# A change to a kernel

A Trainium2 kernel in raw Bass. Each change is traced through the code before it is run; then its result is given, and at the end why.

## The inputs

From the reference program:

~~~python
D_MODEL = 1024
BATCH = 1
SEQ = 512
DEPTH = 1
CHUNK = 64
D_MIX = D_MODEL
D_LRU = D_MIX // 2
LRU_BLOCKS = 8
LRU_BLOCK = D_LRU // LRU_BLOCKS
CONV_WIDTH = 4
LRU_C = 8.0
GLA_HEADS = 4
GLA_DV = (D_MIX - D_LRU) // GLA_HEADS
GLA_DK = GLA_DV // 2
GLA_K = GLA_HEADS * GLA_DK
GLA_V = GLA_HEADS * GLA_DV
GATE_RANK = 16
GATE_TAU = 16.0
D_FF = ((8 * D_MODEL // 3 + 255) // 256) * 256
EPS = 1e-6
SPLIT_SIZES = (D_LRU, D_LRU, GLA_K, GLA_K, GLA_V, GLA_V, GATE_RANK)
P_IN = sum(SPLIT_SIZES)
SPLIT_IDX = tuple(int(v) for v in np.cumsum(SPLIT_SIZES)[:-1])
DEPTH_2 = 2
N_A_LAYERS = DEPTH_2 // 2
N_B_LAYERS = DEPTH_2 - N_A_LAYERS
RMS_EPS = 1e-6
RET_HEADS = 4
RET_QK_DIM = D_MODEL // RET_HEADS
RET_V_DIM = 2 * D_MODEL // RET_HEADS
RET_CHUNK = 128
RET_IN = 2 * RET_HEADS * RET_QK_DIM + 2 * RET_HEADS * RET_V_DIM
FFN_HIDDEN = ((8 * D_MODEL + 3 * 256 - 1) // (3 * 256)) * 256
NSA_HEADS = 16
NSA_GROUPS = 4
NSA_REP = NSA_HEADS // NSA_GROUPS
NSA_HEAD_DIM = 64
def setup_inputs(seed=0):
    out = dict(first_inputs(seed))
    for name, value in second_inputs(seed + 1).items():
        if name != "x":
            out[name + "_2"] = value
    return out
def setup_inputs(seed=0):
    import zlib
    import numpy as np
    out = dict(_drawn_inputs(seed))
    spreads = {}
    factors = {'lru_ba': 8.0, 'lru_bi': 8.0}
    for name, (base, spread) in spreads.items():
        noise = np.random.default_rng([zlib.crc32(name.encode()), seed]).standard_normal(out[name].shape)
        drawn = base * np.exp(spread * noise) if base else spread * noise
        out[name] = __import__('jax').numpy.asarray(drawn.astype(out[name].dtype))
    for name, factor in factors.items():
        out[name] = (out[name] * factor).astype(out[name].dtype)
    return out
~~~

## The kernel

This version passes the check below. Parts that the changes do not touch are left out, as marked.

~~~python
from contextlib import ExitStack
import math
import concourse.bass as bass
import numpy as np
from concourse import mybir
F32 = mybir.dt.float32
F32R = mybir.dt.float32r
ACT = mybir.ActivationFunctionType
ALU = mybir.AluOpType
AX_X = mybir.AxisListType.X
S = 512
EPS = 1e-6
NEG = -1.0e30
GUARD = -1.0e20
TINY = 1.1754943508222875e-38
RAW_SLOTS = 3
W_SLOTS = 3
# ... lines 18 to 33 left out
class Plan:
    def __init__(self):
        self.units, self.first, self.bank, self._turn = [], {}, {}, 0
    def turn(self):
# ... lines 38 to 40 left out
    def tile(self, name, m, bank=None):
        kt = K_TILES[name]
        self.first[name, m] = len(self.units)
        self.bank[name, m] = self.turn() if bank is None else bank
        for k in range(0, kt, 8):
            self.units.append((name, m, k * 128, min(8, kt - k) * 128))
# ... lines 47 to 85 left out
        p.tile("nsa_t", m)
    for m in range(2, 8):
        p.tile("nsa_t", m, bank=7)
    for m in range(8):
        p.tile("nsa_out", m)
# ... lines 91 to 94 left out
        self.sem, self.count, self.value, self.known = sem, 0, {}, False
    def counted(self):
        self.count, self.known = 0, True
    def did(self, *keys):
        self.count += 1
        for key in keys:
            self.value[key] = self.count
        return self.sem
    def at(self, key):
        return self.sem, self.value[key] if self.known else 1
# ... lines 105 to 107 left out
def build(nc, D, out):
    p = plan()
    n_units = len(p.units)
    with ExitStack() as ctx:
        def sem(name):
            return ctx.enter_context(nc.semaphore(name))
        def sb(name, shape, dt=F32, stack=ctx):
            return stack.enter_context(nc.sbuf_tensor(name, shape, dt))
        XT = sb("XT", [128, 8, S])
        AH = sb("AH", [128, 8, S], F32R)
        AL = sb("AL", [128, 8, S], F32R)
        RAW = [sb(f"RAW{i}", [128, 1024]) for i in range(RAW_SLOTS)]
        WH = [sb(f"WH{i}", [128, 1024], F32R) for i in range(W_SLOTS)]
        WL = [sb(f"WL{i}", [128, 1024], F32R) for i in range(W_SLOTS)]
        ident = sb("ident", [128, 128])
        ones = sb("ones", [128, 1])
        RS = sb("RS", [128, S])
        ACC = sb("ACC", [128, S])
        SQ = [sb(f"SQ{i}", [128, S]) for i in range(2)]
        T = [sb(f"T{i}", [128, S]) for i in range(4)]
        vec = sb("vec", [128, NVEC])
        small = sb("small", [128, 64])
# ... lines 130 to 134 left out
        BANK = [ctx.enter_context(nc.psum_tensor(f"bank{i}", [128, 512], F32)) for i in range(8)]
# ... lines 136 to 174 left out
        with ExitStack() as ar:
            TT = [sb(f"TT{i}", [128, 4, S], stack=ar) for i in range(2)]
            KHH = sb("KHH", [128, 8, S], F32R, ar)
            KLL = sb("KLL", [128, 8, S], F32R, ar)
            VS = sb("VS", [128, 4, 512], stack=ar)
# ... lines 180 to 186 stand in the diff
                W1 = sb("W1", [128, 16, 256], stack=ac)
# ... lines 188 to 200 stand in the diff
            M[3] = sb("MF3", [128, 8, S], stack=ar)
            HH[3] = sb("HH3", [128, 22, S], F32R, ar)
            HLO[3] = sb("HLO3", [128, 22, S], F32R, ar)
        s_const = sem("s_const")
# ... lines 205 to 208 left out
        s_tt = [sem(f"s_tt{i}") for i in range(2)]
        signals = []
        def signal(name):
            signals.append(Signal(sem(name)))
            return signals[-1]
        matmul = signal("matmul")
        w_high, x_high, squared, rooted = (signal(n) for n in ("w_high", "x_high", "squared", "rooted"))
# ... lines 216 to 228 stand in the diff
            at = VEC_AT[name] + i
            return vec[:, at:at + n]
        lam = V("lru_lambda", 0, 4)
        ab, ee, sden, ss, s2, pol, mx = (small[:, 4 * i:4 * i + 4] for i in range(7))
        cneg, cpos = small[:, 28:32], small[:, 32:36]
        eps = small[:, 63:64]
        gain2, once, twice, both = small[:, 36:44], small[:, 44:48], small[:, 48:52], small[:, 52:56]
        ZT, msk = T[0], T[3]
        SUM2, SQ2 = T[0], (T[2], T[1])
# ... lines 238 to 248 stand in the diff
                weights(e, f)
            for f in range(3, 8):
                e.dma_start(XT[:, f, :], D["xT"][:, f * S:(f + 1) * S]).then_inc(s_x[f], 16)
            for u in range(3, n_units):
                e.wait_ge(*w_high.at(u - RAW_SLOTS))
                e.wait_ge(*w_low.at(u - RAW_SLOTS))
                weights(e, u)
            for f in range(8):
                e.wait_ge(*stream.at(("out", f)))
                e.dma_start(out[f], XT[:, f, :]).then_inc(s_out, 16)
            e.wait_ge(s_out, 128)
        def weights(e, u):
# ... lines 261 to 263 left out
        def pool_program(e):
            e.memset(bd[:, :, :], 0.0).then_inc(zeroed.did("bd"))
            e.wait_ge(*zeroed.at("bd"))
            for i, name in enumerate(("lru_wa", "lru_wi")):
                for half in range(2):
                    rows = slice(64 * half, 64 * half + 64)
                    e.dma_start(bd[rows, 4 * i:4 * i + 4, rows],
                                D[name].rearrange("(f a) i j -> a i f j", a=2)[half]).then_inc(s_bd, 16)
# ... lines 272 to 278 left out
            for h in range(1, 4):
                e.wait_ge(*free_v.at(("scores", h - 1, 3)))
# ... lines 281 to 284 left out
            e.wait_ge(s_scr, 16)
            e.wait_ge(*stream.at(("kv", 7)))
            bias_table(e, 0)
            bias_table(e, 1)
# ... lines 289 to 295 stand in the diff
            e.dma_start(TT[g % 2][:, :, :], src).then_inc(s_tt[g % 2], 16)
        def tensor_program(e):
            tenant = {}
            def enter(b, key):
                if tenant.get(b) is not None:
                    e.wait_ge(*freed(tenant[b]))
                tenant[b] = key
            def part(name, m, kk, x, ready=None, passes=(0, 1, 2)):
                kt, k, u = K_TILES[name], kk % 8, p.first[name, m] + kk // 8
                b, w, sl = p.bank[name, m], u % W_SLOTS, slice(k * 128, (k + 1) * 128)
                for n in passes:
                    if n == 0:
                        if kk == 0:
                            enter(b, (name, m))
                        if k == 0:
                            e.wait_ge(*w_high.at(u))
                        if ready:
                            e.wait_ge(*ready[0](kk))
                    elif n == 1 and ready:
                        e.wait_ge(*ready[1](kk))
# ... lines 316 to 322 stand in the diff
                    elif n == 2 and k == 7:
                        t.then_inc(matmul.did(("unit", u)))
            def tile(name, m, x, ready=None):
                for kk in range(K_TILES[name]):
                    part(name, m, kk, x, ready)
            def tile_by_pass(name, m, x):
                for n in range(3):
                    for kk in range(8):
                        part(name, m, kk, x, passes=(n,))
            def three(name, ms, x, ready, after=None):
                for kk in range(8):
                    for m in ms:
                        part(name, m, kk, x, ready if m == ms[0] else None)
                    if after:
                        after(kk)
            def three_skewed(name, ms, x, ready, after):
                for kk, n in sorted(((kk, n) for kk in range(8) for n in range(3)),
                                    key=lambda q: (q[0] + 2 * q[1], q)):
# ... lines 341 to 343 left out
            def tokens(name, c, x):
                key = (name, c)
                for q in range(4):
                    u = p.first[key] + q
                    w = u % W_SLOTS
                    for tt in range(4):
# ... lines 350 to 352 left out
                        for k in range(2):
                            kk, sl = 2 * q + k, slice(k * 512, (k + 1) * 512)
                            for n in range(3):
# ... lines 356 to 359 left out
                                wt, xx = (WH[w], x[0]) if n == 0 else (WH[w], x[1]) if n == 1 else (WL[w], x[0])
# ... lines 361 to 417 left out
            def split_of(st):
                return lambda kk: x_high.at((st, kk)), lambda kk: x_low.at((st, kk))
# ... lines 420 to 453 left out
            def gla_update():
                for pr in range(2):
                    e.wait_ge(*free_a.at(("kt", pr)))
                    for c in range(8):
                        tt, row = c // 2, 64 * (c % 2)
# ... lines 459 to 520 left out
            def ffn(n, st, squares):
# ... lines 522 to 526 left out
                X = (HH[n], HLO[n])
# ... lines 528 to 581 left out
            X = (RH, RL)
# ... lines 583 to 595 left out
            def hidden(i):
                for ht in range(2):
                    enter(4 + ht, ("hidden", i, ht))
                    if ht == 0:
                        e.wait_ge(s_w1, 16 * (i + 1))
                        e.wait_ge(*kv_v.at(("x2", i)))
# ... lines 602 to 605 left out
            def compressed(i):
# ... lines 607 to 610 left out
                e.wait_ge(*free_a.at(("hidden", i, 1)))
# ... lines 612 to 619 left out
                t.then_inc(matmul.did(("cmp", i)))
            hidden(0)
            compressed(0)
            q_split = split_of("q")
            tile("nsa_t", 8, A, q_split)
            hidden(1)
            compressed(1)
            tile("nsa_t", 0, A)
            enter(6, "gates")
            e.wait_ge(*kv_a.at("sigmoid"))
            for tt in range(4):
# ... lines 631 to 708 stand in the diff
            row_sums("end3")
            spread("end3", rstok)
        def scalar_program(e):
            prepared = [0]
            def ahead(u):
                while prepared[0] <= min(u, n_units - 1):
# ... lines 715 to 720 left out
                    e.activation(WH[v % W_SLOTS][:, 0:n], RAW[v % RAW_SLOTS][:, 0:n], ACT.Copy).then_inc(w_high.did(v))
            def before(name, m):
                ahead(p.first[name, m] + LOOK)
# ... lines 724 to 726 left out
            def high(st, f, gain):
                e.activation(AH[:, f, :], XT[:, f, :], ACT.Copy, scale=V(gain, f)).then_inc(x_high.did((st, f)))
            def square_for_pair(st, f):
# ... lines 730 to 734 left out
                e.activation(SQ[f % 2][:, :], XT[:, f, :], ACT.Square).then_inc(squared.did((st, f)))
            def square_for_sum(st, f, src, *more):
                if f > 2:
                    e.wait_ge(*added.at((st, f - 2)))
                e.activation(SQ[f % 2][:, :] if f else ACC[:, :], src, ACT.Square).then_inc(
                    squared.did((st, f)), *more)
            def root(st, src, n, count, after):
                e.wait_ge(*after)
                e.activation(rtok[:, 0:n], src[:, 0:n], ACT.Sqrt, bias=eps, scale=1.0 / count).then_inc(
# ... lines 744 to 811 left out
            for f in range(2):
                e.wait_ge(*gla_v.at(("bc", f)))
                e.activation(DG[:, f, :], BC[:, f, :].rearrange("p (c t) -> p c t", t=64)[:, :, 63], ACT.Exp,
                             scale=1.0 / 16).then_inc(gla_a.did(("decay", f)))
# ... lines 816 to 827 left out
            for tt in range(4):
# ... lines 829 to 831 left out
                e.activation(VG[:, tt, :], BANK[p.bank["w_in_v", 0, tt]][:, :], ACT.Copy,
                             scale=rstok[:, tt:tt + 1]).then_inc(free_a.did(("w_in_v", 0, tt)))
# ... lines 834 to 937 left out
            for f in range(8):
# ... lines 939 to 945 left out
                e.activation(SQ2[f % 2][:, :] if f else SUM2[:, :], XT[:, f, :], ACT.Square,
                             scale=V("final_norm", f)).then_inc(squared.did(("gained", f)))
# ... lines 948 to 953 left out
            for h in range(4):
# ... lines 955 to 957 left out
                for tt in range(4):
# ... lines 959 to 961 left out
                    e.activation(VR[:, tt, :], BANK[p.bank["ret_v", h, tt]][:, :], ACT.Copy,
                                 scale=rstok[:, tt:tt + 1]).then_inc(free_a.did(("ret_v", h, tt)))
# ... lines 964 to 998 left out
            def halves(own_key, t, half, own, other, *waits):
                rows, rest = slice(64 * half, 64 * half + 64), slice(64 - 64 * half, 128 - 64 * half)
                if other is None:
                    e.activation(own[rows], t[rows], ACT.Copy).then_inc(kv_a.did(own_key))
                    return
                e.activation(own[rows], t[rows], ACT.Copy).then_inc(kv_a.did((own_key, "own")))
                e.activation(other[rest], t[rows], ACT.Copy).then_inc(kv_a.did(own_key))
# ... lines 1006 to 1012 left out
            for tt in range(4):
                e.wait_ge(*matmul.at(("kv_v", 0, tt)))
                e.activation(VS[:, tt, :], BANK[p.bank["kv_v", 0, tt]][:, :], ACT.Copy,
                             scale=rstok[:, tt:tt + 1]).then_inc(free_a.did(("kv_v", 0, tt)))
            for f in range(8):
                high("q", f, "mix_pre1")
            def hidden_act(i):
                for ht in range(2):
                    e.wait_ge(*matmul.at(("hidden", i, ht)))
                    if i == 1 and ht == 0:
                        e.wait_ge(*matmul.at(("cmp", 0)))
                    e.activation(HC[:, ht, :], BANK[4 + ht][:, 0:124], ACT.Silu).then_inc(
                        free_a.did(("hidden", i, ht)))
            hidden_act(0)
            e.wait_ge(*matmul.at(("cmp", 0)))
            e.wait_ge(*set_v.at("kc"))
            e.activation(KCH[:, :, 0:31], BANK[6][:, 0:128].rearrange("p (g n) -> p g n", g=4)[:, :, 0:31],
                         ACT.Copy).then_inc(kv_a.did("kc"))
            before("nsa_t", 8)
            e.wait_ge(*free_v.at(("nsa_t", 8)))
            e.activation(T[3][0:48, :], T[3][0:48, :], ACT.Sigmoid).then_inc(kv_a.did("sigmoid"))
            hidden_act(1)
            def query_high(n):
# ... lines 1036 to 1075 stand in the diff
                if f > 2:
                    before("nsa_out", f)
                branch_out("nsa_out", "nsa_out", "nsa", f)
            opening_ahead("ffn3_in")
            from_bank4("nsa_out")
# ... lines 1081 to 1089 left out
        def vector_program(e):
            prepared = [0]
            def ahead(u):
                while prepared[0] <= min(u, n_units - 1):
# ... lines 1094 to 1097 left out
                    e.tensor_tensor(WL[w][:, 0:n], RAW[r][:, 0:n], WH[w][:, 0:n], ALU.subtract).then_inc(w_low.did(v))
            def before(name, m):
                ahead(p.first[name, m] + LOOK)
# ... lines 1101 to 1108 left out
            def low(st, f, gain):
                e.wait_ge(*x_high.at((st, f)))
                e.scalar_tensor_tensor(AL[:, f, :], XT[:, f, :], V(gain, f), AH[:, f, :], ALU.mult,
                                       ALU.subtract).then_inc(x_low.did((st, f)))
# ... lines 1113 to 1269 left out
            def gla_states():
                for c in range(8):
                    for pr in range(2):
                        src = BANK[4 + 2 * pr + c % 2][:, (c // 2) * 128:(c // 2) * 128 + 128]
                        keys = (("state", pr, c),) if c < 6 else (("state", pr, c), ("update", pr, c % 2))
# ... lines 1275 to 1385 left out
            def post_norm(st, key, post, to):
                def scale(f):
# ... lines 1388 to 1437 left out
                e.tensor_tensor(T[2][:, :], b1[:, :], CS[:, 1, :], ALU.mult).then_inc(ret_v.did((what, h, "even")))
# ... lines 1439 to 1443 left out
            for h in range(4):
# ... lines 1445 to 1469 left out
                    e.tensor_tensor(ST[j][:, :], BANK[p.bank["scores", h, j]][:, 0:n], DEC[:, 0:n],
                                    ALU.mult).then_inc(free_v.did(("scores", h, j)))
# ... lines 1472 to 1486 left out
                for et in range(4):
# ... lines 1488 to 1490 left out
                    e.tensor_tensor(T[et][:, :], T[et][:, :], OR[:, et, :], ALU.mult).then_inc(gate_v.did(("ret", k)))
                    e.wait_ge(*hid_a.at(("r", k)))
                    e.tensor_tensor(RL[:, k, :], T[et][:, :], RH[:, k, :], ALU.subtract).then_inc(hid_v.did(("r", k)))
# ... lines 1494 to 1500 left out
            invert("ret_out", rstok, 4, free_a.at(("sums", "ret_out")))
            stream_in("f2", *post_norm("ret_out", "ret", "mix_post0", "f2"), "ffn_pre0")
            ffn_in(2, "f2", False)
            branch_sums("ffn2_out", "end2")
            opening_ahead("kv_t")
            invert("end2", rstok, 4, free_a.at(("sums", "end2")))
            stream_in("kv", *post_norm("end2", 2, "ffn_post0", "kv"), "kv_norm")
# ... lines 1508 to 1513 stand in the diff
                        e.wait_ge(*free_v.at("kv"))
                    scaled_out(CK[:, n, :], "kv_t", n)
                    return
                t = T[n % 4]
                before("kv_t", n)
                scaled_out(t[:, :], "kv_t", n)
                for half in range(2):
                    k = 4 * (n // 2 - 2) + 2 * (n % 2) + half
                    own, rest = slice(64 * half, 64 * half + 64), slice(64 - 64 * half, 128 - 64 * half)
                    e.wait_ge(*kv_a.at((("k", k), "own")))
                    e.wait_ge(*free_v.at(("kv_t", n)))
                    e.tensor_tensor(KLL[own, k, :], t[own], KHH[own, k, :], ALU.subtract)
                    e.tensor_tensor(KLL[rest, k, :], t[own], KHH[own, k, :], ALU.subtract).then_inc(
                        kv_v.did(("k", k)))
            def windows(i):
                for g in range(4):
                    e.wait_ge(*free_v.at(("kv_t", 2 * i + g // 2)))
                    for par in range(2):
                        src = CK[64 * (g % 2):64 * (g % 2) + 64, 2 * i + g // 2, :]
# ... lines 1533 to 1538 left out
                e.wait_ge(*kv_v.at(("pairs", i)))
                e.tensor_tensor(X2[:, :, :], X2[:, :, :], pe.broadcast_to([128, 16, 124]), ALU.add).then_inc(
# ... lines 1541 to 1546 left out
            before_tokens("kv_v", 0)
# ... lines 1548 to 1550 left out
            e.wait_ge(*kv_a.at("kc"))
            e.tensor_tensor(KCL[:, :, 0:31], BANK[6][:, 0:128].rearrange("p (g n) -> p g n", g=4)[:, :, 0:31],
                            KCH[:, :, 0:31], ALU.subtract).then_inc(free_v.did(("cmp", 0)))
            before("nsa_t", 8)
            e.wait_ge(*matmul.at(("nsa_t", 8)))
            e.wait_ge(*kv_a.at(("k", 7)))
# ... lines 1557 to 1566 stand in the diff
                for half in range(2):
                    own, rest = slice(64 * half, 64 * half + 64), slice(64 - 64 * half, 128 - 64 * half)
                    q = QHL[g % 2][:, 2 * (n % 2) + half, :]
                    e.wait_ge(*kv_a.at(("q", 2 * n + half)))
                    e.wait_ge(*free_v.at(("nsa_t", n)))
                    e.tensor_tensor(q[rest], t[own], q[own], ALU.subtract).then_inc(kv_v.did(("q", 2 * n + half)))
            before("nsa_t", 0)
            query(0)
# ... lines 1575 to 1643 stand in the diff
                if f > 2:
                    before("nsa_out", f)
                if 0 < f < 7:
                    add_square("nsa_out", f)
            opening_ahead("ffn3_in")
            invert("nsa_out", rstok, 4, free_a.at(("sums", "nsa_out")))
            stream_in("f3", *post_norm("nsa_out", "nsa", "mix_post1", "f3"), "ffn_pre1")
            ffn_in(3, "f3", False)
            branch_sums("ffn3_out", "end3")
            invert("end3", rstok, 4, free_a.at(("sums", "end3")))
            scale, update = post_norm("end3", 3, "ffn_post1", "out")
            for f in range(8):
                scale(f)
# ... lines 1657 to 1663 stand in the diff
        block = ctx.enter_context(nc.Block())
        @block.sync
        def _(eng):
            sync_program(eng)
        @block.scalar
        def _(eng):
            scalar_program(eng)
        @block.vector
        def _(eng):
            vector_program(eng)
        @block.tensor
        def _(eng):
            tensor_program(eng)
        @block.gpsimd
        def _(eng):
# ... lines 1679 to 1706 left out
def laid_out(inp):
    a = {k: np.asarray(v) for k, v in inp.items()}
    cols = lambda v: v.reshape(-1, 128).T
# ... lines 1710 to 1735 left out
    half = 2816
# ... lines 1737 to 1749 left out
    d["ret_v"] = token_tiles(w[:, 2048:4096])
# ... lines 1751 to 1753 left out
    d["kv_v"] = token_tiles(w[:, np.r_[768:1024, 1280:1536]])
    w = a["nsa_w_in_2"][0]
    d["nsa_t"] = feature_tiles(w)
    d["nsa_out"] = feature_tiles(a["nsa_w_out_2"][0])
# ... lines 1758 to 1775 left out
~~~

## The check

Each version is built for the chip and then run in the instruction-level simulator with its race detector on. The run must end, and the outputs must be finite and agree with the reference within bounds. A version can fail by a data race, a semaphore race, a deadlock, NaN or inf, wrong values, a read of memory that it has not written, or a refusal by the build. The simulator fills memory that was never written with NaN and refuses most reads of bytes that still belong to an earlier tile. The race detector takes semaphore waits and drains, with what follows from them, as order. Queue order serves between TensorE's matmuls and transposes, except in the row-tile case below; on another engine it does not order a compute instruction's write after an earlier compute instruction's read, whatever the distance. It also counts as data races, when nothing orders them, two engines on one PSUM bank and 32-partition quadrant, reads included; two matmuls from different row tiles of one tiling mode into one bank and quadrant; and two Pool instructions in which different Q7 cores both read or both write the same 16 partitions, the cores being counted from each operand's start partition. A wait on an engine's compute instruction covers its earlier compute instructions. Most reads of SBUF or PSUM bytes last written under another tensor's name are refused, padding included.

## Change 1, to the kernel above

~~~diff
--- before.py
+++ after.py
@@ -180,7 +180,7 @@
             GT = sb("GT", [128, 4, 48], stack=ar)
             KCH = sb("KCH", [128, 4, 32], F32R, ar)
             KCL = sb("KCL", [128, 4, 32], F32R, ar)
-            VC = sb("VC", [32, 4, 64], stack=ar)
+            VC = sb("VC", [128, 4, 64], stack=ar)
             with ExitStack() as ac:
                 CK = sb("CK", [128, 4, S], stack=ac)
                 X2 = sb("X2", [128, 16, 124], stack=ac)
@@ -188,13 +188,15 @@
                 HC = sb("HC", [128, 2, 124], stack=ac)
                 W2 = sb("W2", [128, 2, 2, 128], stack=ac)
             QHL = [sb(f"QHL{i}", [128, 4, S], F32R, ar) for i in range(2)]
-            OT = sb("OT", [128, 4, 1024], stack=ar)
-            SS = [sb(f"SS{i}", [128, S], stack=ar) for i in range(4)] + SQ
-            PT = [sb(f"PT{i}", [128, S], stack=ar) for i in range(3)] + [ACC]
+            SS = [sb(f"SS{i}", [128, S], stack=ar) for i in range(6)] + SQ
+            PT = [sb(f"PT{i}", [128, S], stack=ar) for i in range(7)] + [ACC]
             NM = sb("NM", [128, 8], stack=ar)
             SM = sb("SM", [128, 4, 4], stack=ar)
             CF = sb("CF", [128, 4, 4], stack=ar)
+            CM = sb("CM", [128, 3, 8], stack=ar)
         NSS, NPT = len(SS), len(PT)
+        CS8, CD8 = T[0][:, 0:256], T[0][:, 256:512]
+        PC = [T[1][:, 256 * i:256 * i + 256] for i in range(2)]
         with ExitStack() as ar:
             M["nsa"] = sb("MN", [128, 8, S], stack=ar)
         with ExitStack() as ar:
@@ -216,13 +218,14 @@
         free_a, lru_a, gla_a, gate_a, hid_a, ret_a, kv_a, exped, turned = (
             signal(n) for n in ("free_a", "lru_a", "gla_a", "gate_a", "hid_a", "ret_a", "kv_a", "exped", "turned"))
         w_low, x_low, added, inverse, stream = (signal(n) for n in ("w_low", "x_low", "added", "inverse", "stream"))
-        free_v, lru_v, gla_v, gate_v, hid_v, ret_v, kv_v, scaled, mixed, set_v = (
-            signal(n) for n in ("free_v", "lru_v", "gla_v", "gate_v", "hid_v", "ret_v", "kv_v", "scaled", "mixed",
+        free_v, lru_v, gla_v, gate_v, hid_v, ret_v, kv_v, scaled, weighed, set_v = (
+            signal(n) for n in ("free_v", "lru_v", "gla_v", "gate_v", "hid_v", "ret_v", "kv_v", "scaled", "weighed",
                                 "set_v"))
         zeroed = signal("zeroed")
         def freed(key):
-            by = [s for s in (free_a, free_v, scaled, stream, mixed, gla_v, x_low) if key in s.value]
+            by = [s for s in (free_a, free_v, scaled, stream, gla_v, x_low) if key in s.value]
             return (by or [free_v])[0].at(key)
+        score_bank = {}
         def landed(u):
             return s_raw[u % RAW_SLOTS], 16 * (u // RAW_SLOTS + 1)
         def V(name, i=0, n=1):
@@ -238,11 +241,15 @@
         ROWS = [slice(tt * 128, (tt + 1) * 128) for tt in range(4)]
         ORDER = (0, 3, 1, 2)
         TURN_BANKS = (2, 3, 6)
-        STEPS = [(g, i, r, br) for g in range(4) for r in range(4) for i in ORDER for br in range(3)]
-        TURN, MIX = 3, 6
-        A_GROUP = len(STEPS) // 4
-        def cols(i, br):
-            return 7 + 8 * i if br == 0 else 128 * (i + 1)
+        STEPS = [(f, i, hh, br) for f in range(8) for i in ORDER for br in range(2) for hh in range(2)]
+        N = len(STEPS)
+        PAIR, GROUP = N // 8, N // 4
+        SCALE, TURN, FIRST, SECOND = 4, 6, 9, 11
+        LAST = N + SECOND
+        def out_at(f):
+            return max(PAIR * f + PAIR + SECOND - 4, GROUP * (f // 2) + GROUP) + 1
+        def slot(f):
+            return 4 * (f % 2) + f // 2
         def sync_program(e):
             for f in range(3):
                 e.dma_start(XT[:, f, :], D["xT"][:, f * S:(f + 1) * S]).then_inc(s_x[f], 16)
@@ -289,7 +296,7 @@
             e.wait_ge(*matmul.at(("hidden", 0, 1)))
             e.dma_start(W1[:, :, :], D["cmp_w1"][1]).then_inc(s_w1, 16)
             for g in range(2):
-                e.wait_ge(*free_v.at(("att", A_GROUP * g + A_GROUP - 1)))
+                e.wait_ge(*free_v.at(("att", GROUP * g + GROUP - 1)))
                 bias_table(e, g + 2)
         def bias_table(e, g):
             src = bass.AP(D["scratch"].tensor, 4 * g * 640, [[1, 128], [640, 4], [1, 512]])
@@ -316,7 +323,8 @@
                     elif n == 2 and k == 0:
                         e.wait_ge(*w_low.at(u))
                     wt, xx = (WH[w], x[0]) if n == 0 else (WH[w], x[1]) if n == 1 else (WL[w], x[0])
-                    t = e.matmul(BANK[b][:, :], wt[:, sl], xx[:, kk, :], start=kk == 0 and n == 0,
+                    t = e.matmul(BANK[b][:, :], wt[:, sl], xx[:, slot(kk) if name == "nsa_out" else kk, :],
+                                 start=kk == 0 and n == 0,
                                  stop=kk == kt - 1 and n == 2)
                     if n == 2 and kk == kt - 1:
                         t.then_inc(matmul.did(("unit", u), (name, m)))
@@ -631,78 +639,94 @@
                 t = e.transpose(BANK[6][:, 48 * tt:48 * tt + 48], T[3][0:48, ROWS[tt]], ident[0:48, 0:48])
             t.then_inc(matmul.did("gates"))
             tile("nsa_t", 1, A)
+            used = {"score": 0, "turn": 0}
+            def next_bank(what, banks, key):
+                b = banks[used[what] % len(banks)]
+                used[what] += 1
+                score_bank[key] = b
+                enter(b, key)
+                return BANK[b]
+            def small_scores(f):
+                g = f // 2
+                b = next_bank("score", (0, 1), ("small", f))
+                if f == 0:
+                    e.wait_ge(*free_v.at(("cmp", 0)))
+                for hh in range(2):
+                    e.wait_ge(*kv_a.at(("q", 2 * f + hh)))
+                    e.wait_ge(*kv_v.at(("q", 2 * f + hh)))
+                    for i in range(4):
+                        q = QHL[g % 2][:, 2 * (f % 2) + hh, i * 128:(i + 1) * 128]
+                        out_at = b[:, 128 * hh + 32 * i:128 * hh + 32 * i + 32]
+                        e.matmul(out_at, q, KCH[:, g, :], start=True, stop=False)
+                        t = e.matmul(out_at, q, KCL[:, g, :], start=False, stop=True)
+                t.then_inc(matmul.did(("small", f)))
             def scores(s):
-                g, i, r, br = STEPS[s]
-                h, keys, b = 4 * g + r, cols(i, br), s % 2
-                even = keys + keys % 2
-                q = QHL[g % 2][:, r, i * 128:(i + 1) * 128]
-                enter(b, ("att", s))
-                if (i, br) == (ORDER[0], 0):
-                    e.wait_ge(*kv_a.at(("q", h)))
-                    e.wait_ge(*kv_v.at(("q", h)))
-                if s < 3 or (r, i) == (0, ORDER[0]):
-                    if br == 0:
-                        e.wait_ge(*free_v.at(("cmp", 0)))
-                    else:
-                        e.wait_ge(*kv_a.at(("k", 4 * (br - 1) + g)))
-                        e.wait_ge(*kv_v.at(("k", 4 * (br - 1) + g)))
-                if br == 0:
-                    ks = (KCH[:, g, 0:even], KCL[:, g, 0:even])
-                else:
-                    ks = (KHH[:, 4 * (br - 1) + g, 0:keys], KLL[:, 4 * (br - 1) + g, 0:keys])
-                e.matmul(BANK[b][:, 0:even], q, ks[0], start=True, stop=False)
-                e.matmul(BANK[b][:, 0:even], q, ks[1], start=False, stop=True).then_inc(matmul.did(("att", s)))
+                f, i, hh, br = STEPS[s]
+                g, keys = f // 2, 128 * (i + 1)
+                q = QHL[g % 2][:, 2 * (f % 2) + hh, i * 128:(i + 1) * 128]
+                b = next_bank("score", (0, 1), ("att", s))
+                if s % GROUP < 4:
+                    e.wait_ge(*kv_a.at(("k", 4 * br + g)))
+                    e.wait_ge(*kv_v.at(("k", 4 * br + g)))
+                e.matmul(b[:, 0:keys], q, KHH[:, 4 * br + g, 0:keys], start=True, stop=False)
+                e.matmul(b[:, 0:keys], q, KLL[:, 4 * br + g, 0:keys], start=False, stop=True).then_inc(
+                    matmul.did(("att", s)))
+            def small_turn(f):
+                b = next_bank("turn", TURN_BANKS, ("small turn", f))
+                e.wait_ge(*weighed.at(("small", f)))
+                for hh in range(2):
+                    t = e.transpose(b[:, 128 * hh:128 * hh + 128], CD8[:, 128 * hh:128 * hh + 128], ident[:, :])
+                t.then_inc(matmul.did(("small turn", f)))
             def turn(s):
-                g, i, r, br = STEPS[s]
-                b = TURN_BANKS[s % 3]
-                k = 7 + 8 * i if br == 0 else 128
-                enter(b, ("turn", s))
-                e.wait_ge(*exped.at(s))
-                for j in range(1 if br == 0 else i + 1):
-                    t = e.transpose(BANK[b][0:k, j * 128:(j + 1) * 128], SS[s % NSS][:, j * 128:j * 128 + k],
-                                    ident[:, :])
+                b = next_bank("turn", TURN_BANKS, ("turn", s))
+                e.wait_ge(*weighed.at(s))
+                for j in range(STEPS[s][1] + 1):
+                    t = e.transpose(b[:, ROWS[j]], SS[s % NSS][:, ROWS[j]], ident[:, :])
                 t.then_inc(matmul.did(("turn", s)))
-            def values(s):
-                g, i, r, br = STEPS[s]
-                b = 4 + (s // 3) % 2
-                k = 7 + 8 * i
-                if br == 0:
-                    enter(b, ("mix", s // 3))
-                    if s == 0:
-                        e.wait_ge(*free_v.at(("cmp", 1)))
-                e.wait_ge(*free_a.at(("turn", s)))
-                if br == 0:
-                    t = e.matmul(BANK[b][:, 0:64], PT[s % NPT][0:k, 0:128], VC[0:k, g, :], start=True, stop=True)
-                else:
-                    c = 64 * g + 256 * (br - 1)
-                    if s < 3:
-                        e.wait_ge(*free_a.at(("kv_v", 0, 3)))
-                    for j in range(i + 1):
-                        t = e.matmul(BANK[b][:, 64 * br:64 * br + 64], PT[s % NPT][:, j * 128:(j + 1) * 128],
-                                     VS[:, j, c:c + 64], start=j == 0, stop=j == i)
-                t.then_inc(matmul.did(("values", s)))
-            for s in range(len(STEPS) + MIX):
-                if TURN <= s < len(STEPS) + TURN:
+            def values(u, br):
+                f, i, _, _ = STEPS[4 * u]
+                c = 64 * (f // 2) + 256 * br
+                if br == 0 and i == ORDER[0]:
+                    enter(4 + f % 2, ("out", f))
+                if u == 0:
+                    e.wait_ge(*free_a.at(("kv_v", 0, 3)))
+                e.wait_ge(*free_a.at(("turn", 4 * u + 2 * br + 1)))
+                for j in range(i + 1):
+                    for hh in range(2):
+                        t = e.matmul(BANK[4 + f % 2][64 * hh:64 * hh + 64, ROWS[i]], VS[:, j, c:c + 64],
+                                     PT[(4 * u + 2 * br + hh) % NPT][:, ROWS[j]], start=br == 0 and j == 0, stop=False)
+                t.then_inc(matmul.did(("values", u, br)))
+            def small_values(u):
+                f, i, _, _ = STEPS[4 * u]
+                if u == 0:
+                    e.wait_ge(*free_v.at(("cmp", 1)))
+                e.wait_ge(*free_a.at(("small turn", f)))
+                rows = slice(32 * i, 32 * i + 32)
+                for hh in range(2):
+                    t = e.matmul(BANK[4 + f % 2][64 * hh:64 * hh + 64, ROWS[i]], VC[rows, f // 2, :],
+                                 PC[f % 2][rows, 128 * hh:128 * hh + 128], start=False, stop=True)
+                t.then_inc(matmul.did(("mix", u)))
+            for s in range(LAST):
+                if s < N and s % PAIR == 0:
+                    small_scores(s // PAIR)
+                if TURN <= s < N + TURN:
+                    if (s - TURN) % PAIR == 0:
+                        small_turn((s - TURN) // PAIR)
                     turn(s - TURN)
-                if s < len(STEPS):
+                if s < N:
                     scores(s)
-                if s >= MIX:
-                    values(s - MIX)
-                g, at = s // A_GROUP, s % A_GROUP
-                if g < 3 and at < 16:
-                    part("nsa_t", 2 * g + 2 + at // 8, at % 8, A)
-            for f in range(8):
-                b = 2 + f % 4
-                enter(b, ("ot", f))
-                if f == 0:
-                    e.wait_ge(*mixed.at((len(STEPS) // 3 - 1, 2)))
-                for i in range(4):
-                    t = e.transpose(BANK[b][:, ROWS[i]], OT[:, i, f * 128:(f + 1) * 128], ident[:, :])
-                t.then_inc(matmul.did(("ot", f)))
-            three("nsa_out", (0, 1, 2), A, split_of("o"))
-            tile_by_pass("nsa_out", 3, A)
+                if s >= FIRST and (s - FIRST) % 4 == 0 and s < N + FIRST:
+                    values((s - FIRST) // 4, 0)
+                if s >= SECOND and (s - SECOND) % 4 == 0:
+                    values((s - SECOND) // 4, 1)
+                    small_values((s - SECOND) // 4)
+                if s < 3 * GROUP and s % 2 == 0:
+                    part("nsa_t", 2 + s // PAIR, s % PAIR // 2, A)
+            K = (KHH, KLL)
+            three("nsa_out", (0, 1, 2), K, split_of("o"))
+            tile_by_pass("nsa_out", 3, K)
             for m in range(4, 8):
-                tile("nsa_out", m, A)
+                tile("nsa_out", m, K)
             row_sums("nsa_out")
             spread("nsa_out", rstok)
             ffn(3, "f3", False)
@@ -1036,40 +1060,50 @@
                 g = n // 2
                 e.wait_ge(*free_v.at(("nsa_t", n)))
                 if g > 1:
-                    e.wait_ge(*matmul.at(("att", A_GROUP * (g - 1) - 1)))
+                    e.wait_ge(*matmul.at(("att", GROUP * (g - 1) - 1)))
                 for half in range(2):
-                    halves(("q", 2 * n + half), T[n % 4], half, QHL[g % 2][:, 2 * (n % 2) + half, :], None)
+                    halves(("q", 2 * n + half), T[2 + n % 2], half, QHL[g % 2][:, 2 * (n % 2) + half, :], None)
             before("nsa_t", 0)
             e.wait_ge(*matmul.at(("cmp", 1)))
             query_high(0)
             before("nsa_t", 1)
             query_high(1)
-            for s in range(len(STEPS) + MIX):
-                g, at = s // A_GROUP, s % A_GROUP
-                if TURN <= s < len(STEPS) + TURN:
+            for s in range(LAST + 2):
+                if TURN <= s < N + TURN:
                     v = s - TURN
-                    _, i, _, br = STEPS[v]
-                    b = TURN_BANKS[v % 3]
-                    k, n = (7 + 8 * i, 128) if br == 0 else (128, 128 * (i + 1))
+                    f, n = v // PAIR, 128 * (STEPS[v][1] + 1)
+                    if v % PAIR == 0:
+                        e.wait_ge(*matmul.at(("small turn", f)))
+                        if f > 1:
+                            e.wait_ge(*matmul.at(("mix", 4 * f - 5)))
+                        e.activation(PC[f % 2], BANK[score_bank["small turn", f]][:, 0:256], ACT.Copy).then_inc(
+                            free_a.did(("small turn", f)))
                     e.wait_ge(*matmul.at(("turn", v)))
                     if v >= NPT:
-                        e.wait_ge(*matmul.at(("values", v - NPT)))
-                    e.activation(PT[v % NPT][0:k, 0:n], BANK[b][0:k, 0:n], ACT.Copy).then_inc(free_a.did(("turn", v)))
-                if s < len(STEPS):
-                    _, i, _, br = STEPS[s]
-                    keys, o = cols(i, br), (s // 3) % 4
+                        e.wait_ge(*matmul.at(("values", (v - NPT) // 4, (v - NPT) % 4 // 2)))
+                    e.activation(PT[v % NPT][:, 0:n], BANK[score_bank["turn", v]][:, 0:n], ACT.Copy).then_inc(
+                        free_a.did(("turn", v)))
+                if s < N:
+                    _, i, hh, br = STEPS[s]
+                    u, scores = s // 4, SS[s % NSS][:, 0:128 * (i + 1)]
                     e.wait_ge(*free_v.at(("att", s)))
-                    if br == 0 and s >= 12:
-                        e.wait_ge(*mixed.at(("weights", s // 3 - 4)))
-                    e.activation(SS[s % NSS][:, 0:keys], SS[s % NSS][:, 0:keys], ACT.Exp, bias=NM[:, s % 8:s % 8 + 1],
-                                 scale=-1.0, accum_out=SM[:, o, br:br + 1]).then_inc(exped.did(s))
-                if g < 3 and at < 16 and at % 8 == 0:
-                    before("nsa_t", 2 * g + 2 + at // 8)
-                if g < 3 and at < 16 and at % 8 == 7:
-                    query_high(2 * g + 2 + at // 8)
-            for f in range(8):
-                e.wait_ge(*matmul.at(("ot", f)))
-                e.activation(AH[:, f, :], BANK[2 + f % 4][:, :], ACT.Copy).then_inc(x_high.did(("o", f)))
+                    if s % 4 == 0 and u >= 4:
+                        e.wait_ge(*weighed.at(("over", u - 4)))
+                    e.activation(scores, scores, ACT.Exp, bias=NM[:, s % 8:s % 8 + 1], scale=-1.0,
+                                 accum_out=SM[:, u % 4, 2 * hh + br:2 * hh + br + 1]).then_inc(exped.did(s))
+                    if s % PAIR == 0:
+                        e.wait_ge(*weighed.at(("shifted", s // PAIR)))
+                        e.activation(CD8, CD8, ACT.Exp, scale=-1.0).then_inc(exped.did(("small", s // PAIR)))
+                    if s < 3 * GROUP and s % PAIR == 0:
+                        before("nsa_t", 2 + s // PAIR)
+                    if s < 3 * GROUP and s % PAIR == PAIR - 1:
+                        query_high(2 + s // PAIR)
+                for f in range(8):
+                    if s == out_at(f):
+                        e.wait_ge(*matmul.at(("mix", 4 * f + 3)))
+                        e.wait_ge(*matmul.at(("att", GROUP * (f // 2) + GROUP - 1)))
+                        e.activation(KHH[:, slot(f), :], BANK[4 + f % 2][:, :], ACT.Copy).then_inc(
+                            x_high.did(("o", f)))
             before("nsa_out", 0)
             ahead(p.first["nsa_out", 2] + LOOK + 1)
             for f in range(8):
@@ -1508,6 +1542,7 @@
             fourth("kv_t", 3, "kv", False)
             for k in (KCH, KCL):
                 e.memset(k[:, :, :].bitcast(F32), 0.0).then_inc(set_v.did("kc"))
+            e.memset(VC[:, :, :], 0.0).then_inc(set_v.did("vc"))
             def kv_tile(n):
                 if n < 4:
                     if n == 0:
@@ -1557,10 +1592,12 @@
             e.tensor_tensor(T[3][0:48, :], BANK[p.bank["nsa_t", 8]][0:48, :], RS[0:48, :], ALU.mult).then_inc(
                 free_v.did(("nsa_t", 8)))
             e.wait_ge(*matmul.at(("cmp", 1)))
-            e.tensor_copy(VC[0:31, :, :], BANK[7][0:31, 0:256].rearrange("p (g d) -> p g d", g=4)).then_inc(
-                free_v.did(("cmp", 1)))
+            e.wait_ge(*set_v.at("vc"))
+            for i in range(4):
+                e.tensor_copy(VC[32 * i:32 * i + 31, :, :],
+                              BANK[7][0:31, 0:256].rearrange("p (g d) -> p g d", g=4)).then_inc(free_v.did(("cmp", 1)))
             def query(n):
-                g, t = n // 2, T[n % 4]
+                g, t = n // 2, T[2 + n % 2]
                 e.wait_ge(*matmul.at(("nsa_t", n)))
                 e.scalar_tensor_tensor(t[:, :], BANK[p.bank["nsa_t", n]][:, :], 0.125, RS[:, :], ALU.mult,
                                        ALU.mult).then_inc(free_v.did(("nsa_t", n)))
@@ -1575,69 +1612,105 @@
             e.wait_ge(*matmul.at("gates"))
             e.tensor_copy(GT[:, :, :], BANK[6][:, 0:192].rearrange("p (a b) -> p a b", a=4)).then_inc(
                 free_v.did("gates"))
+            e.wait_ge(*free_v.at("gates"))
+            e.reciprocal(GT[:, :, :], GT[:, :, :]).then_inc(set_v.did("gates"))
             before("nsa_t", 1)
             query(1)
+            e.wait_ge(*kv_v.at(("k", 3)))
+            e.memset(CS8, NEG).then_inc(set_v.did("small"))
+            def bias_wait(f):
+                e.wait_ge(s_tt[f // 2 % 2], 16 * (f // 4 + 1))
+            def by_head(t):
+                return t.rearrange("p (a b k) -> p a b k", a=2, b=4)
+            small, shifted = by_head(CS8), by_head(CD8)
+            top, total, weight = (CM[:, n, :].rearrange("p (a b) -> p a b", a=2) for n in range(3))
+            def over_keys(t):
+                return bass.AP(t.tensor, t.offset, [*t.ap, [0, 32]])
+            def gates_of(f, i, br, n, step):
+                g = GT[:, i, 6 * f + br:6 * f + br + 1]
+                return bass.AP(g.tensor, g.offset, [g.ap[0], [3, 2], [step, n]])
+            def small_scores(f):
+                g, r = f // 2, 2 * (f % 2)
+                b = BANK[score_bank["small", f]][:, 0:256].rearrange("p (a b k) -> p a b k", a=2, b=4)
+                if f % 2 == 0:
+                    bias_wait(f)
+                e.wait_ge(*matmul.at(("small", f)))
+                e.wait_ge(*set_v.at("small"))
+                if f > 0:
+                    e.wait_ge(*weighed.at(("shifted", f - 1)))
+                for i in range(4):
+                    row, k = TT[g % 2][:, r, :], 7 + 8 * i
+                    bias = bass.AP(row.tensor, row.offset + 128 * i + 96, [row.ap[0], [512, 2], [-16, k]])
+                    e.tensor_tensor(small[:, :, i, 0:k], b[:, :, i, 0:k], bias, ALU.add).then_inc(
+                        free_v.did(("small", f)))
+                e.wait_ge(*free_v.at(("small", f)))
+                e.tensor_reduce(top, small, AX_X, ALU.max).then_inc(weighed.did(("top", f)))
+                e.wait_ge(*weighed.at(("top", f)))
+                if f > 0:
+                    e.wait_ge(*matmul.at(("small turn", f - 1)))
+                e.scalar_tensor_tensor(shifted, over_keys(top), GUARD, small, ALU.max, ALU.subtract).then_inc(
+                    weighed.did(("shifted", f)))
+            def small_weights(f):
+                e.wait_ge(*exped.at(("small", f)))
+                e.tensor_reduce(total, shifted, AX_X, ALU.add).then_inc(weighed.did(("total", f)))
+                e.wait_ge(*weighed.at(("total", f)))
+                if f == 0:
+                    e.wait_ge(*set_v.at("gates"))
+                e.scalar_tensor_tensor(weight, total, TINY, gates_of(f, 0, 0, 4, 48), ALU.max, ALU.mult).then_inc(
+                    weighed.did(("small over", f)))
+                e.wait_ge(*weighed.at(("small over", f)))
+                e.reciprocal(weight, weight).then_inc(weighed.did(("small weight", f)))
+                e.wait_ge(*weighed.at(("small weight", f)))
+                e.tensor_tensor(shifted, shifted, over_keys(weight), ALU.mult).then_inc(weighed.did(("small", f)))
             def biased_scores(s):
-                g, i, r, br = STEPS[s]
-                keys = cols(i, br)
-                row = TT[g % 2][:, r, :]
-                bias = bass.AP(row.tensor, row.offset + 128 * i + (96 if br == 0 else 127),
-                               [row.ap[0], [-16 if br == 0 else -1, keys]])
+                f, i, hh, br = STEPS[s]
+                g, keys = f // 2, 128 * (i + 1)
+                row = TT[g % 2][:, 2 * (f % 2) + hh, :]
+                bias = bass.AP(row.tensor, row.offset + 128 * i + 127, [row.ap[0], [-1, keys]])
                 e.wait_ge(*matmul.at(("att", s)))
-                if s % A_GROUP == 0:
-                    e.wait_ge(s_tt[g % 2], 16 * (g // 2 + 1))
                 if s >= NSS:
                     e.wait_ge(*matmul.at(("turn", s - NSS)))
-                e.tensor_tensor_reduce(SS[s % NSS][:, 0:keys], BANK[s % 2][:, 0:keys], bias, -1.0, -GUARD, ALU.add,
-                                       ALU.min, NM[:, s % 8:s % 8 + 1]).then_inc(free_v.did(("att", s)))
-            def mix(k, br):
-                g, i, r, _ = STEPS[3 * k]
-                dst = OT[:, i, 64 * (4 * g + r):64 * (4 * g + r) + 64]
-                src, c = BANK[4 + k % 2][:, 64 * br:64 * br + 64], CF[:, k % 4, br:br + 1]
-                if br == 0:
-                    e.wait_ge(*matmul.at(("values", 3 * k + 2)))
-                    e.wait_ge(*mixed.at(("weights", k)))
-                    e.tensor_scalar(dst, src, c, None, ALU.mult).then_inc(mixed.did((k, 0)))
-                else:
-                    e.wait_ge(*mixed.at((k, br - 1)))
-                    e.scalar_tensor_tensor(dst, src, c, dst, ALU.mult, ALU.add).then_inc(
-                        mixed.did((k, br), *([("mix", k)] if br == 2 else [])))
-            def floor(k):
-                c = SM[:, k % 4, 0:3]
-                e.wait_ge(*exped.at(3 * k + 2))
-                e.tensor_scalar(c, c, TINY, None, ALU.max).then_inc(mixed.did(("floor", k)))
-            def weigh(k):
-                g, i, r, _ = STEPS[3 * k]
-                c, h = SM[:, k % 4, 0:3], 4 * g + r
-                e.wait_ge(*mixed.at(("floor", k)))
-                e.reciprocal(c, c).then_inc(mixed.did(("over", k)))
-                e.wait_ge(*mixed.at(("over", k)))
-                if k == 0:
-                    e.wait_ge(*free_v.at("gates"))
-                e.tensor_tensor(CF[:, k % 4, 0:3], c, GT[:, i, 3 * h:3 * h + 3], ALU.mult).then_inc(
-                    mixed.did(("weights", k)))
-            blocks = len(STEPS) // 3
-            for s in range(len(STEPS) + MIX + 3):
-                g, at, k = s // A_GROUP, s % A_GROUP, s // 3
-                if s < len(STEPS):
+                e.tensor_tensor_reduce(SS[s % NSS][:, 0:keys], BANK[score_bank["att", s]][:, 0:keys], bias, -1.0,
+                                       -GUARD, ALU.add, ALU.min, NM[:, s % 8:s % 8 + 1]).then_inc(
+                    free_v.did(("att", s)))
+            def weights_of(u):
+                f, i, _, _ = STEPS[4 * u]
+                sums4, c = (t[:, u % 4, :].rearrange("p (a b) -> p a b", a=2) for t in (SM, CF))
+                e.wait_ge(*exped.at(4 * u + 3))
+                if u == 0:
+                    e.wait_ge(*set_v.at("gates"))
+                if u >= 4:
+                    e.wait_ge(*weighed.at(4 * u - 13))
+                e.scalar_tensor_tensor(c, sums4, TINY, gates_of(f, i, 1, 2, 1), ALU.max, ALU.mult).then_inc(
+                    weighed.did(("over", u)))
+                e.wait_ge(*weighed.at(("over", u)))
+                e.reciprocal(c, c).then_inc(weighed.did(("weights", u)))
+            def weigh(s):
+                _, i, hh, br = STEPS[s]
+                u, n = s // 4, 2 * hh + br
+                weighted = SS[s % NSS][:, 0:128 * (i + 1)]
+                e.wait_ge(*weighed.at(("weights", u)))
+                e.tensor_scalar(weighted, weighted, CF[:, u % 4, n:n + 1], None, ALU.mult).then_inc(weighed.did(s))
+            for s in range(LAST + 2):
+                if s < N and s % PAIR == 0:
+                    small_scores(s // PAIR)
+                if s < N:
                     biased_scores(s)
-                if s % 3 == 0 and 3 <= k < blocks + 3:
-                    mix(k - 3, 0)
-                    mix(k - 3, 1)
-                if s % 3 == 1 and 3 <= k < blocks + 3:
-                    mix(k - 3, 2)
-                if s % 3 == 1 and 2 <= k < blocks + 2:
-                    floor(k - 2)
-                if s % 3 == 2 and 2 <= k < blocks + 2:
-                    weigh(k - 2)
-                if g < 3 and at < 16 and at % 8 == 0:
-                    before("nsa_t", 2 * g + 2 + at // 8)
-                if g < 3 and at < 16 and at % 8 == 7:
-                    query(2 * g + 2 + at // 8)
-            for f in range(8):
-                e.wait_ge(*x_high.at(("o", f)))
-                e.tensor_tensor(AL[:, f, :], BANK[2 + f % 4][:, :], AH[:, f, :], ALU.subtract).then_inc(
-                    x_low.did(("o", f), ("ot", f)))
+                if s % 4 == 0 and SCALE <= s < N + SCALE:
+                    weights_of((s - SCALE) // 4)
+                if SCALE <= s < N + SCALE:
+                    weigh(s - SCALE)
+                if s < N and s % PAIR == 2:
+                    small_weights(s // PAIR)
+                if s < 3 * GROUP and s % PAIR == 0:
+                    before("nsa_t", 2 + s // PAIR)
+                if s < 3 * GROUP and s % PAIR == PAIR - 1:
+                    query(2 + s // PAIR)
+                for f in range(8):
+                    if s == out_at(f):
+                        e.wait_ge(*x_high.at(("o", f)))
+                        e.tensor_tensor(KLL[:, slot(f), :], BANK[4 + f % 2][:, :], KHH[:, slot(f), :],
+                                        ALU.subtract).then_inc(x_low.did(("o", f), ("out", f)))
             before("nsa_out", 0)
             ahead(p.first["nsa_out", 2] + LOOK + 1)
             for f in range(8):
@@ -1657,7 +1730,7 @@
                 if f:
                     update(f - 1)
             update(7)
-        for program in (sync_program, pool_program, tensor_program, scalar_program, vector_program):
+        for program in (tensor_program, sync_program, pool_program, scalar_program, vector_program):
             program(Counting())
         for s in signals:
             s.counted()
~~~

### Trace

1. Hunks in order.
- VC grows to [128,4,64]. OT goes. SS and PT become 8 slots each, ending in SQ and ACC. CM is new. CS8 and CD8 alias T[0], PC aliases T[1].
- Signal `mixed` becomes `weighed` and leaves `freed`. `score_bank` is a new dict.
- STEPS: N=128, PAIR=16, GROUP=32, LAST=139; `out_at`, `slot`.
- Pool: the bias_table wait uses GROUP.
- `part`: nsa_out reads `slot(kk)`.
- Tensor: small_scores, scores (banks 0,1), turns (2,3,6), values and small_values (4,5); nsa_out reads KHH/KLL.
- Scalar: queries use T[2], T[3]; PC/PT copies, exps, KHH write.
- Vector: VC memset, four VC copies, GT reciprocal, CS8 memset, weights, KLL write.
- The counting pass runs tensor_program first, filling `score_bank`.

2. Space. OT removes 16 KiB per partition. Two SS and four PT add 12 KiB, CM 96 B; VC costs the same bytes per partition. The arena shrinks.

3. Schedule constants. `out_at(f)` = max(16f+23, 32(f//2)+32)+1 gives 33, 40, 65, 72, ..., 129, 136, all below LAST+2=141. On TensorE, `values(u,0)` stands at s=4u+9, and `values(u,1)` with `small_values(u)` at 4u+11; u=31 lands at 135. `enter(4, ("out",2))` at s=41 waits on x_low ("out",0), issued by vector at s=33, which needs ("mix",3) from tensor s=23. No cycle there.

4. Does the weights chain deadlock? Vector at s=4u+4 waits for exped(4u+3). Scalar at s=4u+3 first copies turn 4u-3, which needs weighed(4u-3) from vector s=4u+1. Vector `biased_scores(s)` waits for ("turn", s-8), issued at tensor s-2. Tensor `turn(s-6)` needs weigh from vector s-2. `small_turn(f)` at 16f+6 needs small_weights at 16f+2, which needs scalar's exp at 16f. Scalar s=33 waits for ("att",31). Every edge points backwards in s.

5. SS reuse with 8 slots. The write at s waits for turn s-8, which followed weigh(s-8) and so exp(s-8). That also covers the NM[s%8] read. PT[v%8] waits for values((v-8)//4, (v-8)%4//2); for v=10 that is values(0,1), the reader of PT[2] and PT[3], issued at tensor s=11 while the copy stands at scalar s=16. SM[u%4] waits for ("over",u-4). CF[u%4] waits for weighed(4u-13), the last weigh of u-4. PC[f%2] waits for ("mix",4f-5), the last block of f-2. All closed.

6. KHH/KLL overwrite. slot(0)=0 and slot(1)=4 are the K slots `4*br+g` for g=0. The scalar write waits for ("att",31), the last reader. The vector write waits for x_high ("o",f), which follows from it. Scores of g=1 use slots 1 and 5. No overlap.

7. T[0] memset: who read T[0] last? `kv_tile(4)` uses T[0], and its KLL reads end with kv_v ("k",1), covered by `e.wait_ge(*kv_v.at(("k", 3)))`. The scalar halves were waited for by vector before those reads. PC in T[1] was last read by kv_tile(5); the PC write follows the small chain, which follows that wait. CD8 is first written whole by `shifted`. For f>0 it waits for ("small turn", f-1). `top` is rewritten after ("shifted", f-1).

8. T[2+n%2]. `query(n)` rewrites the tile of query n-2 with only a wait on matmul ("nsa_t",n). The q writes of n-2 were awaited by `small_scores(n-2)` on TensorE through kv_a and kv_v. The parts of tile n are issued from s=16(n-2), after small_scores in that same trip, so the order follows. For `query(1)` on T[3], tile nsa_t 1 follows the gates transposes on TensorE, and vector waits for "gates".

9. PSUM flags. small_scores: each 32-column group is start then stop, back to back, so later starts clear only finished groups. values: hh=0 writes quadrants 0-1, hh=1 quadrants 2-3. The Trainium skill's page PSUM — Partial Sum Buffer says groups in different quadrants are independent, and that a start clears bits but not data. Block u's group ends with small_values at 4u+11, before the next start at 4u+13. The sums are sound.

10. Row tiles. small_values reads `VC[rows, ...]` and `PC[rows, ...]` with `rows = slice(32*i, 32*i+32)`: K=32, M=64, row tile at 32i. Across u in one f, i runs 0, 3, 1, 2. All write `BANK[4 + f % 2][64*hh:64*hh+64, ROWS[i]]`: same bank, same quadrants, different columns. The same skill page warns that two TensorE writes from different row tiles into one bank and quadrant collide, and queue order does not serve there. So small_values(0) (row tile 0, tensor s=11) and small_values(1) (row tile 96, s=15) need a semaphore chain through ("mix",0) or a later matmul increment.

11. Search for that chain. Waits on TensorE between them:
- s=12: `turn(6)` waits weighed(6), vector s=10, knowing ("att",10); its enter waits the copy of turn 3 or earlier. scores(12) enters after free_v ("att",10).
- s=13: weighed(7), vector s=11, which knows ("att",11). In the loop `scores(11)` precedes `values(0,1)` and `small_values(0)`, so this is too early. `values(1,0)` waits for free_a ("turn",5), scalar s=11, knowing ("turn",5), also earlier.
- s=14: `turn(8)` waits for weighed(8), issued at vector s=12, after `biased_scores(12)` did `e.wait_ge(*matmul.at(("att", 12)))`.
("att",12) is incremented at tensor s=12, after ("mix",0). A wait on an engine's compute instruction covers its earlier compute instructions. So small_values(0) is ordered before turn(8), hence before s=15. In general, weigh(4u+8) follows att(4u+12), and turn(4u+8) at s=4u+14 precedes small_values(u+1).

12. Last trips, where no scores remain (s≥128). small_values(29) at 127, (30) at 131, (31) at 135, all f=7 in bank 5, with i=3, 1, 2.
- 29→30: vector's last att wait is ("att",127), before ("mix",29). Tensor s=128-131 waits include weighed(122..125), which know nothing past att 127; values(30,0) at 129 waits for free_a ("turn",121), from before; values(30,1) at 131 waits for free_a ("turn",123). Turn 123 was issued at tensor s=129, after 127, and the scalar copy waits on it. Ordered.
- 30→31: values(31,1) at 135 waits for ("turn",127), issued at s=133, after 131. Ordered.
This chain holds for every u: turn 4u+7 stands at s=4u+13.

13. Mixed modes. values (K=128) and small_values (K=32) share bank and quadrant back to back. The check counts only row tiles of one tiling mode, so this pair is served by queue order. The hh pair shares a row tile on disjoint quadrants.

14. Two engines on bank 4/5. Scalar reads after ("mix",4f+3); vector reads after x_high; TensorE re-enters after ("out",f). Banks 0/1 and the turn banks pass through `enter` with keys in free_v and free_a. Initial tenants lie partly in lines left out.

15. Values. After the transpose, partition 32i+k of PC holds key k of tile i, matching the VC copies at 32i. Unused columns hold NEG, exp gives 0, and VC row 31 is zeroed. Weight = 1/(max(sum,TINY)·1/gate). For a row with total 0, TINY·(1/gate) ≥ TINY, so its reciprocal is at most 8.5e37, finite, times 0. For other rows 1/gate is finite unless the sigmoid returns 0. `gates_of` indexes 6f+3hh+br, matching h=2f+hh, and SM order 2hh+br matches. The four free_v increments per key keep the last count. VC copies shift from partition 0 to 32i with 31 partitions and one input; starts are quadrant aligned. A row tile at 96 is listed as legal in TensorE: Matmul & The Clock Gate.

16. Forecast. No printed line yields a certain fault. The riskiest new access is small_values across row tiles in one bank, closed by `e.wait_ge(*free_a.at(("turn", 4 * u + 2 * br + 1)))`. Residual risk lies in unprinted bank tenancy and in operand legality at build. A pass is expected.

Verdict before the run: it passes the check (chance of passing: 66 in 100).

### Result

The version deadlocked.

~~~text
DeadlockException: Deadlock detected!
simulate(): machine quiescent with 5 timeline(s) still parked — deadlock:
  Core 0: PE waits for DVE, DVE waits for PE.
  Core 0: PE is stuck at I-15073 (EventSemaphore, just before kernel.py:696): stream (Sem140) is 24 and must be >= 33. DVE I-6725 (TensorTensor, kernel.py:1430) would add 1, but comes 527 instructions after I-5986, where DVE is stuck; 15 more instructions would add to it.
  Core 0: DVE is stuck at I-5986 (EventSemaphore, just before kernel.py:1673): matmul (Sem122) is 473 and must be >= 476. PE I-15075 (Matmult, kernel.py:696) would add 1, but comes 2 instructions after I-15073, where PE is stuck; 348 more instructions would add to it.
  Core 0: ACT is stuck at I-2791 (EventSemaphore, just before kernel.py:1084): matmul (Sem122) is 473 and must be >= 475. PE I-15075 (Matmult, kernel.py:696) would add 1, but comes 2 instructions after I-15073, where PE is stuck; 348 more instructions would add to it.
  Core 0: PL is stuck at I-18506 (DMACopy, kernel.py:303): free_v (Sem141) is 273 and must be >= 300. DVE I-18611 (ISA, kernel.py:1673) would add 1, but comes 2 instructions after I-5986, where DVE is stuck; 155 more instructions would add to it.
  Core 0: SP is stuck at I-811 (EventSemaphore, just before kernel.py:270): w_high (Sem123) is 249 and must be >= 250. ACT I-2835 (Activation, kernel.py:745) would add 1, but comes 28 instructions after I-2791, where ACT is stuck; 76 more instructions would add to it.
~~~

## Trying a fix

PE stops on stream, 24 where 33 is needed, at the `enter(4 + f % 2, ("out", f))` of `values(8, 0)`, trip 41: f is 2 and bank 4's tenant is ("out", 0). `freed` scans stream before x_low, and stream already owns ("out", f), the final residual that the sync program waits for. The change also put ("out", f) into x_low, so the wrong signal wins. That stream update follows attention. matmul stays at 473, the score of step 41. Trip 42 would raise it to 475 with `turn(36)`, which ACT awaits, and to 476 with `scores(42)`, which DVE awaits. Pool and SP queue up behind DVE and ACT. The tenant needs a key held by x_low alone. ("ot", f), which the change retired, serves; reordering `freed` could redirect other keys. The other new tenant keys show no such clash in printed lines.

~~~diff
--- before.py
+++ after.py
@@ -688,5 +688,5 @@
                 c = 64 * (f // 2) + 256 * br
                 if br == 0 and i == ORDER[0]:
-                    enter(4 + f % 2, ("out", f))
+                    enter(4 + f % 2, ("ot", f))
                 if u == 0:
                     e.wait_ge(*free_a.at(("kv_v", 0, 3)))
@@ -1711,5 +1711,5 @@
                         e.wait_ge(*x_high.at(("o", f)))
                         e.tensor_tensor(KLL[:, slot(f), :], BANK[4 + f % 2][:, :], KHH[:, slot(f), :],
-                                        ALU.subtract).then_inc(x_low.did(("o", f), ("out", f)))
+                                        ALU.subtract).then_inc(x_low.did(("o", f), ("ot", f)))
             before("nsa_out", 0)
             ahead(p.first["nsa_out", 2] + LOOK + 1)
~~~

The wait at trip 41 becomes x_low for output 0, issued by the vector loop at trip 33 after ("mix", 3) from trip 23, so it is met. Later entries into banks 4 and 5 come at 57, 73 and 89, after vector trips 40, 65 and 72. No count or space changes. The run stopped in the third feature pair, so a race or wrong value in later trips, or in the `nsa_out` reads of `KHH` and `KLL`, could still be hidden; none was found in printed lines. Chance of passing: 80 in 100.

The patched version passed the check.

The run confirms that the renamed key removes the deadlock, and that no second fault stood behind it in this check; the patched version was not run on a chip. The patch cures the fault: the wait at the bank's entry and the sync program's wait on `stream` both stay, and `freed` now finds `x_low` for the entry. It gives up no overlap and no part of the change. The forecast's "57, 73 and 89" is incomplete: entries also come at 105 and 121, after vector trips 97 and 104.

## Why change 1 failed

The rule lies in the code of `freed`: the first signal in its tuple that holds the key supplies the wait, whichever signal the writer meant. Before the change the attention outputs were released as `("ot", f)`, apart from the residual's key. A chip would hang too (not run): the waits form a cycle on every schedule, and the Trainium skill's page Debugging Trainium Hangs names unsatisfiable semaphore waits as a cause.

The trace in hindsight. Step 3 went wrong: "`enter(4, ("out",2))` at s=41 waits on x_low ("out",0) ... No cycle there." It reached the exact instruction that stalls, but took the signal from the line where the diff writes the key. It did not walk the tuple in `freed` or look for an older use of the key. The lines were printed: `e.wait_ge(*stream.at(("out", f)))` in `sync_program`, and `post_norm("end3", 3, "ffn_post1", "out")`, which places the producer at the end of the vector program.

Step 14 repeats the error with "TensorE re-enters after ("out",f)": in the failing version that wait is not on the KLL write. Step 4's "Every edge points backwards in s" holds only for the edges it lists; this one points past the loop. Step 16's "No printed line yields a certain fault" is false. Step 7 also says too much with "The scalar halves were waited for by vector before those reads": the wait there is on the `"own"` copy alone, and `halves` then reads the tile again for `other`. That second read of T[0] is ordered before the memset by the later `e.wait_ge(*kv_a.at(("k", 7)))`, so no race follows. The counts in steps 2 and 3 recount correctly.

To carry over. When a change adds a key that a helper resolves by searching several signals in order, look for that key on every signal in the list, unchanged code included, and trace the wait on the first match.
